# Start-up of the first mixer layer: constant loads moved earlier onto the sync queue, identity matmuls that keep the PE busy, and a regrouped input-projection loop

A Trainium2 kernel in Tile, reviewed for correctness before it was run.

## The reference

~~~python
import math
import jax
import jax.numpy as jnp
from jax import lax
import numpy as np
D_MODEL = 1024
BATCH = 1
SEQ = 256
DEPTH = 2
D_MIX = D_MODEL
RWKV_HEADS = 4
RWKV_HEAD_DIM = 64
D_RWKV = RWKV_HEADS * RWKV_HEAD_DIM
DECAY_LORA = 64
AAA_LORA = 64
MV_LORA = 32
GATE_LORA = 128
D_RWKV_SHIFT = 3 * D_RWKV + DECAY_LORA + AAA_LORA + GATE_LORA
W_DECAY_SCALE = 0.6065306597126334
GN_EPS = 64e-5
DIFF_HEADS = 4
DIFF_QK_DIM = 64
DIFF_V_DIM = 2 * DIFF_QK_DIM
D_DIFF_QK = DIFF_HEADS * 2 * DIFF_QK_DIM
D_DIFF = DIFF_HEADS * DIFF_V_DIM
ROT_DIM = DIFF_QK_DIM // 4
ROPE_THETA = 500000.0
Q_BLOCK = 128
SUBLN_EPS = 1e-5
POOL_WINDOWS = (2, 4, 8, 16)
POOL_GROUPS = len(POOL_WINDOWS)
POOL_GROUP_DIM = 64
D_POOL = POOL_GROUPS * POOL_GROUP_DIM
P_IN_FIRST = D_RWKV_SHIFT + 2 * D_DIFF_QK + D_DIFF + D_POOL
P_IN_REST = P_IN_FIRST + MV_LORA
D_FF = 3584
N_EXPERTS = 8
TOP_K = 2
NORM_EPS = 1e-6
N_DENSE = (DEPTH + 1) // 2
N_MOE = DEPTH // 2
kernel_name = 'hybrid_rwkv7_diffattn_pool_moe_encoder'
def split_cols(t, sizes):
    offs = np.cumsum([0] + list(sizes))
    return [t[..., int(offs[i]):int(offs[i + 1])] for i in range(len(sizes))]
def rmsnorm(x, g, eps=NORM_EPS):
    xf = x.astype(jnp.float32)
    y = xf * lax.rsqrt(jnp.mean(xf * xf, axis=-1, keepdims=True) + eps)
    return (y * g.astype(jnp.float32)).astype(x.dtype)
def centred_shift(u, mu):
    prev = jnp.pad(u[:, :-1], ((0, 0), (1, 0), (0, 0)))
    nxt = jnp.pad(u[:, 1:], ((0, 0), (0, 1), (0, 0)))
    return u + mu[0] * (prev - u) + mu[1] * (nxt - u)
def wkv7_scan(r, w, k, v, kk, a, reverse):
    bsz, _, h, n = r.shape
    def step(state, inp):
        r_t, w_t, k_t, v_t, kk_t, a_t = inp
        sa = jnp.einsum('bhvk,bhk->bhv', state, -kk_t)
        state = (state * w_t[:, :, None, :]
                 + sa[..., None] * (kk_t * a_t)[:, :, None, :]
                 + v_t[..., None] * k_t[:, :, None, :])
        return state, jnp.einsum('bhvk,bhk->bhv', state, r_t)
    xs = tuple(jnp.swapaxes(t, 0, 1) for t in (r, w, k, v, kk, a))
    s0 = jnp.zeros((bsz, h, n, n), jnp.float32)
    _, y = lax.scan(step, s0, xs, reverse=reverse)
    return jnp.swapaxes(y, 0, 1)
def rwkv7_mixer(u, v_down, v_first, tshift, decay_bias, decay_up, iclr_bias, iclr_up,
                gate_up, k_k, k_a, r_k, lnx_w, lnx_b, vres_bias, vres_up):
    f32 = jnp.float32
    bsz, seq, _ = u.shape
    us = centred_shift(u, tshift).astype(f32)
    r, k, v, xw, xa, xg = split_cols(us, (D_RWKV, D_RWKV, D_RWKV, DECAY_LORA, AAA_LORA, GATE_LORA))
    if v_first is None:
        v_first = v
    else:
        v = v + (v_first - v) * jax.nn.sigmoid(vres_bias + v_down.astype(f32) @ vres_up)
    g = jax.nn.sigmoid(xg) @ gate_up
    hs = (bsz, seq, RWKV_HEADS, RWKV_HEAD_DIM)
    kk = (k * k_k).reshape(hs)
    kk = kk * lax.rsqrt(jnp.maximum(jnp.sum(kk * kk, axis=-1, keepdims=True), 1e-24))
    rh = r.reshape(hs)
    vh = v.reshape(hs)
    ys = []
    bonuses = []
    for d in range(2):
        w = jnp.exp(-W_DECAY_SCALE * jax.nn.sigmoid(decay_bias[d] + jnp.tanh(xw) @ decay_up[d]))
        a = jax.nn.sigmoid(iclr_bias[d] + xa @ iclr_up[d])
        kd = (k * (1.0 + (a - 1.0) * k_a)).reshape(hs)
        ys.append(wkv7_scan(rh, w.reshape(hs), kd, vh, kk, a.reshape(hs), reverse=(d == 1)))
        bonuses.append(jnp.sum(rh * kd * r_k, axis=-1, keepdims=True) * vh)
    y = ys[0] + ys[1]
    mu = jnp.mean(y, axis=-1, keepdims=True)
    var = jnp.mean(jnp.square(y - mu), axis=-1, keepdims=True)
    y = ((y - mu) * lax.rsqrt(var + GN_EPS)).reshape(bsz, seq, D_RWKV) * lnx_w + lnx_b
    out = (y + (bonuses[0] + bonuses[1]).reshape(bsz, seq, D_RWKV)) * g
    return out.astype(u.dtype), v_first
def partial_rope(t, positions):
    half = ROT_DIM // 2
    inv_freq = jnp.power(ROPE_THETA, -(jnp.arange(half, dtype=jnp.float32) * 2.0 / ROT_DIM))
    ang = positions.astype(jnp.float32)[..., None] * inv_freq
    cos = jnp.cos(ang)[:, :, None, None, :]
    sin = jnp.sin(ang)[:, :, None, None, :]
    tf = t[..., :ROT_DIM].astype(jnp.float32)
    t1, t2 = tf[..., :half], tf[..., half:]
    rot = jnp.concatenate([t1 * cos - t2 * sin, t2 * cos + t1 * sin], axis=-1)
    return jnp.concatenate([rot.astype(t.dtype), t[..., ROT_DIM:]], axis=-1)
def diff_attention(q, k, v, positions, lambda_q, lambda_k, subln_w, lam_init):
    f32 = jnp.float32
    bsz, seq, _ = q.shape
    H, Dk, Dv = DIFF_HEADS, DIFF_QK_DIM, DIFF_V_DIM
    q = partial_rope(q.reshape(bsz, seq, H, 2, Dk), positions)
    k = partial_rope(k.reshape(bsz, seq, H, 2, Dk), positions)
    nb = seq // Q_BLOCK
    qb = q.reshape(bsz, nb, Q_BLOCK, H, 2, Dk).transpose(1, 0, 3, 4, 2, 5)
    kh = k.transpose(0, 2, 3, 1, 4)
    vh = v.reshape(bsz, seq, H, Dv).transpose(0, 2, 1, 3)
    lq = lambda_q.astype(f32)
    lk = lambda_k.astype(f32)
    lam = jnp.exp(jnp.sum(lq[0] * lk[0])) - jnp.exp(jnp.sum(lq[1] * lk[1])) + lam_init
    scale = DIFF_QK_DIM ** -0.5
    def block(q_blk):
        s = jnp.einsum('bhmqd,bhmkd->bhmqk', q_blk, kh).astype(f32) * scale
        p = jax.nn.softmax(s, axis=-1)
        attn = p[:, :, 0] - lam * p[:, :, 1]
        return jnp.einsum('bhqk,bhkd->bhqd', attn.astype(vh.dtype), vh)
    o = lax.map(block, qb)
    o = o.transpose(1, 0, 3, 2, 4).reshape(bsz, seq, H, Dv)
    o = rmsnorm(o, subln_w, SUBLN_EPS) * (1.0 - lam_init)
    return o.reshape(bsz, seq, D_DIFF)
def pool_mixer(u, pool_mix, pool_scale):
    f32 = jnp.float32
    bsz, seq, c = u.shape
    uf = u.astype(f32)
    csum = jnp.concatenate([jnp.zeros((bsz, 1, c), f32), jnp.cumsum(uf, axis=1)], axis=1)
    t = jnp.arange(seq)
    outs = []
    for g, w in enumerate(POOL_WINDOWS):
        sl = slice(g * POOL_GROUP_DIM, (g + 1) * POOL_GROUP_DIM)
        cs = csum[..., sl]
        lo = jnp.clip(t - w // 2, 0, seq)
        hi = jnp.clip(t + (w - w // 2), 0, seq)
        cnt = (hi - lo).astype(f32)[None, :, None]
        outs.append((cs[:, hi] - cs[:, lo]) / cnt - uf[..., sl])
    pooled = jnp.stack(outs, axis=2)
    mixed = jnp.einsum('bsgc,gcd->bsgd', pooled, pool_mix).reshape(bsz, seq, c)
    return (mixed * pool_scale).astype(u.dtype)
def swiglu(h, w_gate, w_up, w_down):
    return (jax.nn.silu(h @ w_gate) * (h @ w_up)) @ w_down
def moe_swiglu(h, router, w_gate, w_up, w_down):
    f32 = jnp.float32
    bsz, seq, d = h.shape
    t = h.reshape(-1, d)
    logits = (t @ router).astype(f32)
    top_val, top_idx = lax.top_k(logits, TOP_K)
    gates = jax.nn.softmax(top_val, axis=-1)
    combine = jnp.sum(jax.nn.one_hot(top_idx, N_EXPERTS, dtype=f32) * gates[..., None], axis=1)
    out = jnp.zeros((t.shape[0], d), f32)
    for e in range(N_EXPERTS):
        out = out + combine[:, e:e + 1] * swiglu(t, w_gate[e], w_up[e], w_down[e]).astype(f32)
    return out.reshape(bsz, seq, d).astype(h.dtype)
def setup_inputs(seed: int = 0) -> dict:
    key = jax.random.key(seed)
    ks = iter(jax.random.split(key, 48))
    f32 = jnp.float32
    L = DEPTH
    def nrm(shape, scale):
        return scale * jax.random.normal(next(ks), shape, f32)
    def gain(shape):
        return 1.0 + 0.1 * jax.random.normal(next(ks), shape, f32)
    def unif(shape, lo, hi):
        return jax.random.uniform(next(ks), shape, f32, lo, hi)
    x = jax.random.normal(next(ks), (BATCH, SEQ, D_MODEL), f32)
    offset = jax.random.randint(next(ks), (BATCH, 1), 0, SEQ, dtype=jnp.int32)
    positions = jnp.arange(SEQ, dtype=jnp.int32)[None, :] + offset
    return {
        'x': x,
        'positions': positions,
        'norm_mix': gain((L, D_MODEL)),
        'w_in_first': nrm((D_MODEL, P_IN_FIRST), D_MODEL ** -0.5),
        'w_in_rest': nrm((L - 1, D_MODEL, P_IN_REST), D_MODEL ** -0.5),
        'tshift': unif((L, 2, D_RWKV_SHIFT), 0.0, 0.5),
        'decay_bias': unif((L, 2, D_RWKV), -3.0, 3.0),
        'decay_up': nrm((L, 2, DECAY_LORA, D_RWKV), DECAY_LORA ** -0.5),
        'iclr_bias': nrm((L, 2, D_RWKV), 0.5),
        'iclr_up': nrm((L, 2, AAA_LORA, D_RWKV), AAA_LORA ** -0.5),
        'gate_up': nrm((L, GATE_LORA, D_RWKV), GATE_LORA ** -0.5),
        'k_k': gain((L, D_RWKV)),
        'k_a': gain((L, D_RWKV)),
        'r_k': nrm((L, RWKV_HEADS, RWKV_HEAD_DIM), 0.3),
        'lnx_w': gain((L, D_RWKV)),
        'lnx_b': nrm((L, D_RWKV), 0.02),
        'vres_bias': nrm((L - 1, D_RWKV), 0.5),
        'vres_up': nrm((L - 1, MV_LORA, D_RWKV), MV_LORA ** -0.5),
        'lambda_q': nrm((L, 2, DIFF_QK_DIM), 0.1),
        'lambda_k': nrm((L, 2, DIFF_QK_DIM), 0.1),
        'subln_w': gain((L, DIFF_V_DIM)),
        'pool_mix': nrm((L, POOL_GROUPS, POOL_GROUP_DIM, POOL_GROUP_DIM), POOL_GROUP_DIM ** -0.5),
        'pool_scale': gain((L, D_POOL)),
        'w_out': nrm((L, D_MIX, D_MODEL), D_MIX ** -0.5),
        'norm_ffn': gain((L, D_MODEL)),
        'ffn_gate': nrm((N_DENSE, D_MODEL, D_FF), D_MODEL ** -0.5),
        'ffn_up': nrm((N_DENSE, D_MODEL, D_FF), D_MODEL ** -0.5),
        'ffn_down': nrm((N_DENSE, D_FF, D_MODEL), D_FF ** -0.5),
        'router': nrm((N_MOE, D_MODEL, N_EXPERTS), D_MODEL ** -0.5),
        'exp_gate': nrm((N_MOE, N_EXPERTS, D_MODEL, D_FF), D_MODEL ** -0.5),
        'exp_up': nrm((N_MOE, N_EXPERTS, D_MODEL, D_FF), D_MODEL ** -0.5),
        'exp_down': nrm((N_MOE, N_EXPERTS, D_FF, D_MODEL), D_FF ** -0.5),
        'norm_out': gain((D_MODEL,)),
    }
def reference(x, positions, norm_mix, w_in_first, w_in_rest, tshift, decay_bias, decay_up,
              iclr_bias, iclr_up, gate_up, k_k, k_a, r_k, lnx_w, lnx_b, vres_bias, vres_up,
              lambda_q, lambda_k, subln_w, pool_mix, pool_scale, w_out, norm_ffn,
              ffn_gate, ffn_up, ffn_down, router, exp_gate, exp_up, exp_down, norm_out):
    v_first = None
    for l in range(DEPTH):
        h = rmsnorm(x, norm_mix[l])
        if l == 0:
            proj = h @ w_in_first
            u_rwkv, q, k, v, u_pool = split_cols(proj, (D_RWKV_SHIFT, D_DIFF_QK, D_DIFF_QK, D_DIFF, D_POOL))
            v_down, vb, vu = None, None, None
        else:
            proj = h @ w_in_rest[l - 1]
            u_rwkv, v_down, q, k, v, u_pool = split_cols(
                proj, (D_RWKV_SHIFT, MV_LORA, D_DIFF_QK, D_DIFF_QK, D_DIFF, D_POOL))
            vb, vu = vres_bias[l - 1], vres_up[l - 1]
        y_a, v_first = rwkv7_mixer(u_rwkv, v_down, v_first, tshift[l], decay_bias[l], decay_up[l],
                                   iclr_bias[l], iclr_up[l], gate_up[l], k_k[l], k_a[l], r_k[l],
                                   lnx_w[l], lnx_b[l], vb, vu)
        lam_init = 0.8 - 0.6 * math.exp(-0.3 * l)
        y_b = diff_attention(q, k, v, positions, lambda_q[l], lambda_k[l], subln_w[l], lam_init)
        y_c = pool_mixer(u_pool, pool_mix[l], pool_scale[l])
        x = x + jnp.concatenate([y_a, y_b, y_c], axis=-1) @ w_out[l]
        h = rmsnorm(x, norm_ffn[l])
        if l % 2 == 0:
            i = l // 2
            x = x + swiglu(h, ffn_gate[i], ffn_up[i], ffn_down[i])
        else:
            i = l // 2
            x = x + moe_swiglu(h, router[i], exp_gate[i], exp_up[i], exp_down[i])
    return rmsnorm(x, norm_out)
_drawn_inputs = setup_inputs
def setup_inputs(seed=0):
    import zlib
    import numpy as np
    out = dict(_drawn_inputs(seed))
    spreads = {}
    factors = {'lnx_b': 5.041}
    for name, (base, spread) in spreads.items():
        noise = np.random.default_rng([zlib.crc32(name.encode()), seed]).standard_normal(out[name].shape)
        drawn = base * np.exp(spread * noise) if base else spread * noise
        out[name] = jnp.asarray(drawn.astype(out[name].dtype))
    for name, factor in factors.items():
        out[name] = (out[name] * factor).astype(out[name].dtype)
    return out
~~~

## The kernel before

This version passed the check below.

Parts that the change does not touch are left out, as marked.

~~~python
import math
from contextlib import ExitStack, contextmanager, nullcontext
import concourse.bass as bass
import concourse.tile as tile
from concourse import mybir
F32 = mybir.dt.float32
F32R = mybir.dt.float32r
I32 = mybir.dt.int32
AF = mybir.ActivationFunctionType
ALU = mybir.AluOpType
AX = mybir.AxisListType
PSUM = bass.MemoryType.PSUM
T, D, DEPTH, DFF, NE = 256, 1024, 2, 3584, 8
KD = D // 128
H, N = 4, 64
CH = 64
NC = T // CH
WDS = 0.6065306597126334
WINDOWS = (2, 4, 8, 16)
POOL_PAD = 8
ROW_MIX, ROW_FFN, ROW_SHIFT, ROW_DEC, ROW_ICL = 0, 16, 32, 64, 72
ROW_KK, ROW_KA, ROW_RK, ROW_VB, ROW_PS = 80, 84, 88, 92, 94
ROW_OUT = 98
ROW_P = 106
NROWS = 107
C_MSK, C_LVL = 0, 256
C_BLK = C_LVL + 320
C_FREQ = C_BLK + 128
C_CNT = C_FREQ + 16
C_W = C_CNT + 512
C_ID = C_W
C_IOTA, C_LT = C_W + 128, C_W + 256
C_ALL = C_W + 320
def shape_consts():
# ... lines 35 to 54 left out
    c[:, C_FREQ:C_FREQ + 16] = np.tile(
# ... lines 56 to 64 left out
MIX = (("us", 2048, 1), ("lora", 1024, 1), ("lnw", 512, 1), ("qT", 1024, 1), ("kT", 2048, 1), ("BKt", 2048, 1), ("pooled", 512, 1),
       ("pmix", 256, 1), ("zt", 256, 1), ("t2k", 512, 4), ("aT", 512, 2), ("at", 256, 2), ("s1k", 256, 2), ("wv", 1088, 1),
       ("AR", 2048, 1), ("bkuv", 2048, 1), ("qk", 1024, 1), ("ysq", 512, 1), ("gw", 512, 1), ("kk", 512, 1), ("yc", 512, 1),
       ("w4", 1024, 6))
XSPLIT = 2
NAHEAD = 1
FIXED = 2
SEQ = (0, 2, 1, 3, 4, 5, 6, 7)
SLOTS = ("r0 r1 r2 r3 gh0 gl0 r17 r18 r19 r5 msilu mah mal r9 r10 r11 r12 r13 r14 r6 r7 gh1 gl1 whi0 whi1 wlo0 wlo1 myh myl y r8").split()
EPOOL = (0, 1, 2, 4)
LOADS = ("r17 r18 r19 r5 own own msilu mah mal r9 r10 r11 r14 r6 r7 r12 r13 gh1a gh1b gl1a gl1b own myh myl r8 "
         "ya yb own r3").split()
CYCLE = ("r17 r19 r18 r1 r2 r0 r5 own own r9 r10 r11 r14 r6 r7 r12 r13 gh1a gh1b gl1a gl1b own myh myl r8 ya yb own r3").split()
LAT = [1400, 3600, 1400, 4900, 3100, 1400, 400, 300, 1600, 200, 1400, 800, 1200, 9400, 400, 200, 3300, 600, 3400, 600, 7600, 800, 3400, 4500, 2600, 300, 600]
SHACT = (0, 2, 3, 4, 6)
RK = 4
POOLW = (5, 6, 9, 12, 13, 14, 16, 22, 23)
CHAIN = (0, 1, 3, 5, 2, 4)
FILL = (3, 5, 2, 1, 0, 4)
GSTEP, GATES = 4, 1
GC0 = 2
WARM = (7, 5)
SILU, TURN, TURNED = 0, 2, 1
ZPOOL = ((0, 0), (0, 1))
LAST = (0, 0, 0)
class K:
    def __init__(self, tc, ctx, A, out, dbg=None, stop=None):
# ... lines 92 to 94 left out
        self.cp = ctx.enter_context(tc.tile_pool(name="const", bufs=1))
        self.ring = ctx.enter_context(tc.tile_pool(name="ring", bufs=1))
# ... lines 97 to 107 left out
    def bank(self, tag="pa"):
        self.n += 1
        return self.ps.tile([128, 512], F32, tag=tag, name=f"ps{self.n}", bufs=self.banks[tag])
    def psum(self, name, **banks):
        self.banks = banks
        self.ps = self.tc.tile_pool(name=name, bufs=1, space=PSUM, reuse_waits="tile")
# ... lines 114 to 119 left out
    def banks4(self):
        return [self.bank(t) for t in (("pa",) * 4 if "pa" in self.banks else ("pq", "pq", "at", "at"))]
    def dump(self, name, ap):
        if self.dbg is not None and name in self.dbg:
            self.nc.sync.dma_start(self.dbg[name], ap)
    RC = 1024
    def slot(self, tag, dt, own, extra):
# ... lines 127 to 130 left out
        if i % (own + extra) >= extra:
            return self.ring.tile([128, self.RC], dt, tag=tag, name=f"{tag}{self.n}", bufs=own)
        if self.pre.get(tag):
            return self.pre[tag].pop(0)
        return self.ring2.tile([128, self.RC], dt, tag=tag + "x", name=f"{tag}x{self.n}", bufs=extra)
    def raw_slot(self):
# ... lines 137 to 140 left out
        else:
# ... lines 142 to 145 left out
            raw = tag and self.ring2.tile([128, self.RC], F32, tag=tag, name=f"{tag}_{self.n}")
        if raw is None:
            raw = self.slot("raw", F32, 4, self.xraw)
        return raw
    def plain(self, src, a, b):
        raw = self.raw_slot()[:, :a * b].rearrange("p (a b) -> p a b", a=a)
        with self.tc.issue_after(self.load) if self.load else nullcontext():
            self.load = self.nc.sync.dma_start(raw, src).ins
        return raw
    def wload(self, src, a, b, pad=None):
# ... lines 156 to 159 left out
        if pad:
            nc.gpsimd.memset(raw[:, :a * pad], 0.0)
            nc.sync.dma_start(raw[:, :a * pad].rearrange("p (a b) -> p a b", a=a)[:, :, :b], src)
            b = pad
        else:
            with self.tc.issue_after(self.load) if self.load else nullcontext():
                ld = nc.sync.dma_start(raw[:, :a * b].rearrange("p (a b) -> p a b", a=a), src)
            self.load = ld.ins
        with self.tc.issue_after(self.hi_after) if self.hi_after else nullcontext():
            w1 = nc.scalar.copy(hi[:, :a * b], raw[:, :a * b])
        self.w1 = w1.ins
        early = self.early.pop(0) if self.early else None
        if self.wn is not None:
            early = nc.gpsimd if self.wn in POOLW else None
            self.wn += 1
# ... lines 175 to 182 left out
    def behind_split(self):
        with self.tc.issue_after(self.split[0]), self.tc.issue_after(self.split[1]):
            yield
    def mm(self, out, lhsT, rhs, start, stop, skip_group_check=False):
        n, m = rhs.free_size(), lhsT.free_size()
        passes = 1.0 if rhs.dtype == F32R else 4.0
        share = {32: 0.3, 64: 0.55}.get(m, 1.0)
        self.t += max(n, 64 if passes == 4 else 256) * passes / 2.4 * share
        self.nc.tensor.matmul(out, lhsT, rhs, start=start, stop=stop, skip_group_check=skip_group_check)
    def tr(self, out, in_, ident):
        self.t += 107.0
        self.nc.tensor.transpose(out, in_, ident)
    def weave(self, chain, fill):
        live = [[g, self.t, i] for i, gs in enumerate((chain, fill)) for g in gs]
        used = [0.0, 0.0]
        while live:
# ... lines 199 to 205 left out
            for e in ready:
# ... lines 207 to 213 left out
                used[e[2]] += self.t - t0
                if lat is not None:
                    e[1] = self.t + lat
                    break
# ... lines 218 to 223 left out
            if not any(e[2] for e in live if e[1] <= self.t):
                used = [max(used)] * 2 if used[0] > used[1] else used
    def mm3(self, out, xh, xl, wh, wl, start, stop, w_stationary):
        nc = self.nc
        if w_stationary:
            seq = ((wh, xh), (wh, xl), (wl, xh))
        else:
            seq = ((xh, wh), (xh, wl), (xl, wh))
        for i, (l, r) in enumerate(seq):
            self.mm(out, l, r, start=start and i == 0, stop=stop and i == 2, skip_group_check=True)
    def later(self):
        return self.tc.issue_after(self.pow)
    def setup_x(self, P):
        nc, A, cp, mc = self.nc, self.A, self.cp, self.mc
        x = self.x = cp.tile([128, 2, D], F32, name="x")
        self.ident = cp.tile([128, 128], F32, name="ident")
        nc.sync.dma_start(self.ident, A["consts"][:, C_ID:C_ID + 128])
        self.v = cp.tile([128, NROWS], F32, name="vecs")
        dv = self.dv = cp.tile([128, 64], F32, name="dvecs")
        nc.vector.memset(dv[:, 43:59], -0.5)
        nc.vector.memset(dv[:, 42:43], -math.log(2.0))
        xv = A["x"][0].rearrange("(a p) d -> p a d", p=128)
        rows = P.tile([NROWS, 128], F32, name="rows", tag="at", bufs=2)
        nc.sync.dma_start(rows, A["rows"])
        for a in range(2):
            nc.sync.dma_start(x[:, a], xv[:, a])
        pb = self.bank("pr")
        self.tr(pb[:, :NROWS], rows, self.ident[:NROWS, :NROWS])
        nc.vector.tensor_copy(self.v, pb[:, :NROWS])
    def setup(self, P):
        nc, A, cp, mc, v, dv = self.nc, self.A, self.cp, self.mc, self.v, self.dv
        self.Z = mc.tile([128, 3, 2, 2, 128], F32, name="Z")
        self.vfirst = mc.tile([128, 2, 256], F32, name="vfirst")
        mc.tile([128, 4096], F32, name="G0", tag="G")
        self.rst = mc.tile([128, 256], F32, name="rst")
        c = self.c = mc.tile([128, C_W], F32, name="consts")
        self.rks, tmp = mc.tile([128, 4, 2], F32, name="rksel"), self.dtmp
        self.nlam = mc.tile([128, 2], F32, name="nlam")
        self.sin, self.cos = (mc.tile([128, 2, 8], F32, name=n) for n in ("sin", "cos"))
        mc.tile([128, 16], F32, name="mcpad")
        nc.scalar.dma_start(c, A["consts"][:, :C_W])
        self.c2 = cp.tile([128, C_ALL - C_IOTA], F32, name="consts2")
        nc.scalar.dma_start(self.c2, A["consts"][:, C_IOTA:])
        sh = v[:, ROW_SHIFT:ROW_SHIFT + 32].rearrange("p (l i k) -> p l i k", l=2, i=2)
        self.tmp = tmp
        t2 = tmp.rearrange("p (l k) -> p l k", l=2)
        nc.vector.tensor_add(t2, sh[:, :, 0], sh[:, :, 1])
        nc.vector.tensor_scalar(dv[:, 0:16], tmp, -1.0, 1.0, op0=ALU.mult, op1=ALU.add)
        nc.vector.tensor_scalar(dv[:, 16:32], v[:, ROW_DEC:ROW_DEC + 16], 0.5, None, op0=ALU.mult)
        nc.vector.tensor_scalar(dv[:, 32:36], v[:, ROW_KA:ROW_KA + 4], -1.0, 2.0, op0=ALU.mult, op1=ALU.add)
        nc.vector.tensor_scalar(dv[:, 36:40], v[:, ROW_RK:ROW_RK + 4], 0.5, None, op0=ALU.mult)
        nc.vector.tensor_scalar(dv[:, 40:42], v[:, ROW_VB:ROW_VB + 2], 0.5, None, op0=ALU.mult)
        rks = self.rks
        for i in range(4):
            nc.vector.tensor_scalar(rks[:, i, :], c[:, C_BLK:C_BLK + 128:64], dv[:, 36 + i:37 + i], None, op0=ALU.mult)
        with self.later():
            nc.gpsimd.memset(self.Z, 0.0)
        nc.vector.memset(self.rst, 1.0)
        nc.vector.memset(self.rst.rearrange("p (c t) -> p c t", t=64)[:, :, 0:1], 0.0)
        nc.vector.tensor_reduce(self.i4, self.ident.rearrange("p (g t) -> p t g", t=32), axis=AX.X, op=ALU.add)
    def setup2(self, sp):
        nc, A, cp, c = self.nc, self.A, self.mc, self.c
        q = nc.scalar
        lq = sp.tile([128, 256], F32, name="lamq", tag="s1k", bufs=2)
        lk = sp.tile([128, 256], F32, name="lamk", tag="s1k", bufs=2)
        for t_, nm in ((lq, "lambda_q"), (lk, "lambda_k")):
            q.dma_start(t_, bass.AP(tensor=A[nm].tensor, offset=A[nm].offset, ap=[[0, 128], [1, 256]]))
        nc.vector.tensor_mul(lq, lq, lk)
        ls = sp.tile([128, 4], F32, name="lams")
        nc.vector.tensor_reduce(ls, lq.rearrange("p (a b) -> p a b", b=64), axis=AX.X, op=ALU.add)
        nc.scalar.activation(ls, ls, AF.Exp)
        nl = self.nlam
# ... lines 296 to 299 left out
        pi = sp.tile([128, 2], I32, name="posi")
        q.dma_start(pi, A["positions"].rearrange("b (a p) -> p (b a)", p=128))
        pf = sp.tile([128, 2], F32, name="posf")
        nc.vector.tensor_copy(pf, pi)
        ang = sp.tile([128, 16], F32, name="ang")
        for a in range(2):
            nc.vector.tensor_scalar(ang[:, a * 8:a * 8 + 8], c[:, C_FREQ:C_FREQ + 8], pf[:, a:a + 1], None, op0=ALU.mult)
        n_ = self.tmp
        MAGIC = 1.5 * 2 ** 23
        nc.vector.tensor_scalar(n_, ang, 1.0 / (2 * math.pi), MAGIC, op0=ALU.mult, op1=ALU.add)
        nc.vector.tensor_scalar(n_, n_, -MAGIC, None, op0=ALU.add)
        c1 = 6.28125
        c2 = 0.0019350051879882812
        c3 = 2 * math.pi - c1 - c2
        for cc in (c1, c2, c3):
            nc.vector.scalar_tensor_tensor(ang, n_, -cc, ang, op0=ALU.mult, op1=ALU.add)
        nc.vector.tensor_scalar(ang, ang, 3.1415925, -3.1415925, op0=ALU.min, op1=ALU.max)
        f = lambda t_: t_.rearrange("p a b -> p (a b)")
        nc.scalar.activation(f(self.sin), ang, AF.Sin)
        self.sin2 = nc.scalar.activation(ang, ang, AF.Sin, scale=0.5).ins
        nc.vector.tensor_mul(ang, ang, ang)
        nc.vector.tensor_scalar(f(self.cos), ang, -2.0, 1.0, op0=ALU.mult, op1=ALU.add)
    def rsqrt(self, out, in_, mul, add, n):
        nc = self.nc
        self.pre_pow = nc.vector.tensor_scalar(out, in_, mul, add, op0=ALU.mult, op1=ALU.add).ins
        self.pow = nc.gpsimd.tensor_tensor(out, out, self.dv[:, 43:43 + n], op=ALU.pow).ins
    def norm_start(self, row, hT):
        self.nrow, self.nT = row, hT
        self.ss = self.cp.tile([128, 2], F32, name="nss", tag="nss", bufs=2)
        self.r = self.cp.tile([128, 2], F32, name="nr", tag="nr", bufs=2)
# ... lines 330 to 332 left out
    def norm_part(self, halves, banks):
        nc = self.nc
        hh, hl = self.nT
        n = len(halves) * 128
        t = slice(halves[0] * 128, halves[0] * 128 + n)
        bs = [self.bank(tag) for tag in banks]
        for m, a in enumerate(halves):
            for k in range(KD):
                self.tr(bs[k // 2][:, (k % 2) * n + m * 128:(k % 2) * n + m * 128 + 128], self.x[:, a, k * 128:k * 128 + 128], self.ident)
        def each(q, f):
            for j in range(2):
                k = 2 * q + j
                f(k, bs[q][:, j * n:j * n + n], self.v[:, self.nrow + k:self.nrow + k + 1])
        def hi(k, b, g):
            self.hi = nc.scalar.activation(hh[:, k, t], b, AF.Copy, scale=g).ins
        def lo(k, b, g):
            nc.vector.scalar_tensor_tensor(hl[:, k, t], b, g, hh[:, k, t].bitcast(F32), op0=ALU.mult, op1=ALU.subtract)
        if len(halves) == 1:
            for q in range(4):
# ... lines 352 to 357 left out
    def finish_x(self, parts, acc, half, sq):
        nc = self.nc
        lo = []
        for a in range(2):
            for n_, f in enumerate(parts):
                f(a)
                if a and n_ == len(parts) - 2:
                    lo.append(half(0))
                    if sq:
# ... lines 367 to 378 left out
    def rstd_rows(self, bank, R):
        b = self.bank(bank)
        for a in range(2):
            self.mm(b[:, a * 128:a * 128 + 128], self.r[:, a:a + 1].to_broadcast([128, 128]), self.ident, start=True, stop=True)
        self.nc.scalar.copy(R, b[:, :T])
        return R
    def route_half(self, a, lt, xT, banks):
        nc = self.nc
        t = slice(a * 128, a * 128 + 128)
        for k4 in range(2):
            b = self.bank(banks[k4])
            for j in range(4):
                k = k4 * 4 + j
                self.tr(b[:, j * 128:j * 128 + 128], self.x[:, a, k * 128:k * 128 + 128], self.ident)
            dst, src = xT[:, 4 * k4:4 * k4 + 4, t], b.rearrange("p (k t) -> p k t", k=4)
            if a and k4:
                nc.vector.tensor_copy(dst, src)
            else:
                self.hi = nc.scalar.copy(dst, src).ins
        def logits(q):
            for k in range(0 if q else KD):
                self.mm(lt[32 * (k % 4):32 * (k % 4) + 32, t], self.rt[:, k], xT[:, k, t], start=a == 0 and k < 4, stop=a == 1 and k >= 4,
                        skip_group_check=True)
        return logits
    def mixer(self, l, P):
        nc, A = self.nc, self.A
        F = self.flags = set()
        for tag, n, bufs in MIX:
            P.tile([128, n], F32, name=tag, tag=tag, bufs=bufs)
        if l == 0:
            self.setup_x(P)
            self.norm_start(ROW_MIX, self.mix_T())
            ws = []
# ... lines 412 to 416 left out
            first = self.split[0]
            with self.tc.issue_after(first):
                for a in range(2):
                    self.stat(a, P.tile([128, D], F32, name="nsq", tag="us"))
        else:
            ws = []
            self.lg = self.cp.tile([128, 2, NE], F32, name="lg")
            self.vup = P.tile([32, 256], F32, name="vup", tag="at", bufs=2)
            with self.later():
                nc.gpsimd.dma_start(self.vup, A["vres_up"][l - 1])
        v, dv = self.v, self.dv
        hh, hl = self.nT
        win = A["w_in_first"] if l == 0 else A["w_in_rest"][0]
        wk = win.rearrange("(k p) c -> p k c", p=128)
        us = P.tile([128, 8, T], F32, name="us", tag="us")
        lora = P.tile([128, 2, 2, 256], F32, name="lora", tag="lora")
        pa = self.banks4()
        forder = (6, 7, 2, 3, 0, 1, 4, 5)
        for k in range(KD):
            wh, wl = ws.pop(0) if ws else self.wload(wk[:, k:k + 1, 0:1024], 1, 1024)
            for n_, f in enumerate(forder):
                b = pa[n_ // 2][:, (n_ % 2) * 256:(n_ % 2) * 256 + 256]
                self.mm3(b, hh[:, k], hl[:, k], wh[:, 0, f * 128:f * 128 + 128], wl[:, 0, f * 128:f * 128 + 128],
                         k == 0 and n_ % 2 == 0, k == KD - 1, True)
            if k == RK:
                R = self.R = self.rstd_rows("pr", P.tile([128, T], F32, name="R", tag="pooled"))
            if k == 3:
                if l == 0:
                    with self.tc.issue_after(first):
                        self.setup(P)
                        self.setup2(P)
                with self.tc.issue_after(self.split[0] if l else self.sin2):
                    nc.scalar.activation(P.tile([128, 2], F32, name="tanh"), dv[:, :2], AF.Tanh)
# ... lines 450 to 452 left out
        if l == 0:
            kT = P.tile([128, 2, 1024], F32R, name="kTs", tag="kT")
            self.spare = {n: [P.tile([128, 1024], F32R, name=t_ + "s", tag=t_), kT[:, i_]]
                          for i_, (n, t_) in enumerate((("whi", "qk"), ("wlo", "qT")))}
        if l > 0:
            self.ahead.append(self.wload(wk[:, :, 1024:1056], KD, 32, pad=128))
        self.ahead.append(self.wload(wk[:, 0:4, o_q + 1536:o_q + 1792], 4, 256))
        u = self.mc.tile([128, 8, T], F32, name="u", tag="G")
        def shifted(f, eng):
            b = u[:, forder.index(f)]
            i = l * 8 + f
            m0 = v[:, ROW_SHIFT + l * 16 + f:ROW_SHIFT + l * 16 + f + 1]
            m1 = v[:, ROW_SHIFT + l * 16 + 8 + f:ROW_SHIFT + l * 16 + 8 + f + 1]
            if eng is nc.scalar:
                nc.scalar.activation(us[:, f], b, AF.Copy, scale=dv[:, i:i + 1])
            else:
                eng.tensor_scalar(us[:, f], b, dv[:, i:i + 1], None, op0=ALU.mult)
            nc.vector.scalar_tensor_tensor(us[:, f, 1:], b[:, :T - 1], m0, us[:, f, 1:], op0=ALU.mult, op1=ALU.add)
            nc.vector.scalar_tensor_tensor(us[:, f, :T - 1], b[:, 1:], m1, us[:, f, :T - 1], op0=ALU.mult, op1=ALU.add)
        for n_ in range(4):
            nc.vector.tensor_mul(u[:, 2 * n_:2 * n_ + 2], pa[n_].rearrange("p (f t) -> p f t", f=2),
                                 R[:, None, :].to_broadcast([128, 2, T]))
            for f in ((6,), (2, 3), (), (0, 1, 4, 5, 7))[n_]:
# ... lines 476 to 479 left out
        S = self.S = {}
# ... lines 481 to 483 left out
        fill = [self.qk_post(l, P), self.attn(l, P, 0), self.attn(l, P, 1), self.attn_out(l, P),
                self.proj(l, P, hh, hl, wk), self.out_rest(l, P)]
        self.weave([chain[i] for i in CHAIN], [fill[i] for i in FILL])
        self.dump(f"xm{l}", self.x)
    def mix_T(self):
        return [self.mc.tile([128, KD, T], F32R, name=f"hT_{n}", tag=f"hT_{n}") for n in "hl"]
    def w4(self, P, nm):
        return P.tile([128, 1024], F32, tag="w4", name=nm, bufs=6)
    @staticmethod
    def swp(ap):
        return ap.rearrange("p (x a t) -> p x a t", a=2, t=64)[:, :, ::-1, :]
    def rwkv(self, l, P, _):
        nc, A, F, S = self.nc, self.A, self.flags, self.S
        c, v, dv, ident = self.c, self.v, self.dv, self.ident
        w4 = lambda nm: self.w4(P, nm)
        us = S["us"]
        r_, k_ = us[:, 0:2], us[:, 2:4]
        lora = S["lora"]
        with self.later():
            nc.gpsimd.memset(lora, 0.0)
        nc.sync.dma_start(lora[0:64, 0], A["decay_up"][l].rearrange("i a c -> a i c"))
        nc.sync.dma_start(lora[64:128, 1], A["iclr_up"][l].rearrange("i a c -> a i c"))
        yield LAT[0]
        nc.scalar.activation(us[0:64, 6], us[0:64, 6], AF.Tanh)
        cs = w4("cs").rearrange("p (d h t) -> p d h t", d=2, h=2)
        ta = w4("ta").rearrange("p (d h t) -> p d h t", d=2, h=2)
        for n_, (dst, off) in enumerate(((cs, 16), (ta, 24))):
            for d in range(2):
                b = self.bank("pr")
                for hp in range(2):
                    self.mm(b[:, hp * 256:hp * 256 + 256], lora[:, n_, d, hp * 128:hp * 128 + 128], us[:, 6], start=True, stop=True)
                for hp in range(2):
                    i = off + (l * 2 + d) * 2 + hp
                    nc.scalar.activation(dst[:, d, hp], b[:, hp * 256:hp * 256 + 256], AF.Tanh, scale=0.5, bias=dv[:, i:i + 1])
        kk = P.tile([128, 2, 256], F32, name="kk", tag="kk")
        kkf = kk.rearrange("p a b -> p (a b)")
# ... lines 520 to 524 left out
        W = P.tile([128, 2, 8, 65], F32, name="Wd", tag="wv")
# ... lines 526 to 535 left out
        rn = P.tile([128, 8], F32, name="rn")
        nc.vector.tensor_scalar(rn, b[:, :8], 1e-24, None, op0=ALU.max)
        nc.gpsimd.tensor_tensor(rn, rn, dv[:, 43:51], op=ALU.pow)
        rb = ksq[:, 512:1024].rearrange("p (a n) -> p a n", n=64)
        nc.vector.tensor_copy(rb, rn[:, :, None].to_broadcast([128, 8, 64]))
        IW = w4("IW").rearrange("p (d c t) -> p d c t", d=2, c=8)
        rst = self.rst
        for d in range(2):
# ... lines 544 to 550 left out
            nc.scalar.activation(IW[:, d].rearrange("p c t -> p (c t)"), cs[:, d].rearrange("p h t -> p (h t)"), AF.Exp,
                                 scale=-1.0, bias=dv[:, 42:43])
        yield LAT[2]
        b = self.bank("pr")
        for hp in range(2):
            for a in range(2):
                self.tr(b[:, hp * 256 + a * 128:hp * 256 + a * 128 + 128], ksq[:, 512 + (a * 2 + hp) * 128:512 + (a * 2 + hp) * 128 + 128], ident)
        nc.vector.tensor_mul(kkf, kkf, b)
        AR = S["AR"] = P.tile([128, 2, 8, 2, 64], F32, name="AR", tag="AR")
        BK = S["BK"] = P.tile([128, 2, 2, 2, 256], F32, name="BK", tag="bkuv")
# ... lines 561 to 565 left out
        for d in range(2):
            for hp in range(2):
                i = l * 2 + hp
                nc.scalar.activation(kd[:, d, hp], ta[:, d, hp], AF.Identity, scale=v[:, ROW_KA + i:ROW_KA + i + 1],
                                     bias=dv[:, 32 + i:33 + i])
            nc.vector.tensor_mul(AR[:, d, :, 0], kk8, W[:, d, :, d:64 + d])
            nc.gpsimd.tensor_mul(AR[:, d, :, 1], r8, W[:, d, :, 1 - d:65 - d])
# ... lines 573 to 584 left out
        wcx = S["wcx"] = P.tile([128, 3, 4], F32, name="wcx")
# ... lines 586 to 597 left out
        for a in range(2):
            for hp in range(2):
                self.mm(bbk[:, a * 4 + hp * 2:a * 4 + hp * 2 + 2], rkd[:, hp * 256 + a * 128:hp * 256 + a * 128 + 128],
                        self.rks[:, l * 2 + hp], start=True, stop=True)
        S["bon"] = P.tile([128, 8], F32, name="bon")
        nc.vector.tensor_copy(S["bon"], bbk[:, :8])
        F.add("bon")
    def rwkv_inv(self, l, P, d):
        nc, F, S, c, ident = self.nc, self.flags, self.S, self.c, self.ident
        while f"ops{d}" not in F:
            yield None
        yield (LAT[24] + LAT[25] * d)
        AR, BK = S["AR"], S["BK"]
        if "G" not in S:
            S["G"] = self.mc.tile([128, 2, 4, 4, 128], F32, name="G", tag="G")
# ... lines 613 to 630 left out
        F.add(f"gram{d}")
        f3 = lambda ap: ap.rearrange("p (g t) -> p g t", t=32)
        def new(lev):
            t_ = self.w4(P, f"inv{d}{lev}")
            X, Y, T_, S_ = (t_[:, 256 * i:256 * i + 256] for i in range(4))
            m = c[:, C_LVL + lev * 64 + d * 32:C_LVL + lev * 64 + d * 32 + 32]
# ... lines 637 to 644 left out
        X, Y, T_, S_ = new(0)
# ... lines 646 to 649 left out
        for lev in range(1, 5):
# ... lines 651 to 660 left out
            T_, S_ = Tn, Sn
# ... lines 662 to 690 left out
    def rwkv_v(self, l, P):
        nc, A, F, S, ident = self.nc, self.A, self.flags, self.S, self.ident
        us = S["us"]
        gup = P.tile([128, 256], F32, name="gup", tag="zt")
        with self.later():
            nc.gpsimd.dma_start(gup, A["gate_up"][l])
        lw = P.tile([128, 2, 256], F32, name="lnw", tag="lnw")
# ... lines 698 to 702 left out
        BK = S["BK"]
        BKt = S["BKt"] = P.tile([128, 2, 2, 4, 128], F32, name="BKt", tag="BKt")
# ... lines 705 to 711 left out
        vs = P.tile([128, 2, 256], F32, name="vs", tag="yc")
        nc.gpsimd.tensor_copy(self.swp(vs.rearrange("p h t -> p (h t)")),
                              us[:, 4:6].rearrange("p h (x a t) -> p (h x) a t", a=2, t=64))
        sg = P.tile([128, 256], F32, name="sg", tag="s1k", bufs=2)
        nc.scalar.activation(us[:, 7], us[:, 7], AF.Tanh, scale=0.5)
        nc.gpsimd.tensor_scalar(self.swp(sg), us[:, 7].rearrange("p (x a t) -> p x a t", a=2, t=64), 0.5, 0.5, op0=ALU.mult, op1=ALU.add)
        UV = S["UV"] = P.tile([128, 4, 2, 256], F32, name="UV", tag="bkuv")
# ... lines 719 to 723 left out
        vtok = P.tile([128, 2, 4, 64], F32, name="vtok", tag="lora")
# ... lines 725 to 736 left out
        gw = S["gw"] = P.tile([128, 2, 256], F32, name="gw", tag="gw")
        gb = S["gb"] = P.tile([128, 2, 256], F32, name="gb", tag="kk")
# ... lines 739 to 745 left out
    def rwkv_chain(self, l, P):
# ... lines 747 to 762 left out
        for st in range(4):
# ... lines 764 to 780 left out
            Xs = P.tile([128, 256], F32, name="Xs", tag="s1k", bufs=2)
# ... lines 782 to 794 left out
            if st < 3:
# ... lines 796 to 804 left out
                if st:
                    src = P.tile([128, 4, 64], F32, name="zn", tag="s1k", bufs=2)
# ... lines 807 to 813 left out
                if st < 2:
                    zt = P.tile([128, 4, 64], F32, name="zt", tag="zt")
# ... lines 816 to 827 left out
        sm = P.tile([128, 8], F32, name="gsm")
        nc.vector.tensor_reduce(sm, yv, axis=AX.X, op=ALU.add)
        nc.vector.tensor_scalar(sm, sm, 1.0 / 64, None, op0=ALU.mult)
        yc = P.tile([128, 2, 256], F32, name="yc", tag="yc")
        ycv = yc.rearrange("p a (h n) -> p (a h) n", n=64)
        nc.vector.tensor_sub(ycv, yv, sm[:, :, None].to_broadcast([128, 8, 64]))
        ysq = P.tile([128, 2, 256], F32, name="ysq", tag="ysq")
        nc.scalar.activation(ysq, yc, AF.Square)
        sv = P.tile([128, 8], F32, name="gsv")
# ... lines 837 to 860 left out
    def outproj(self, l, P, ks, first, last):
# ... lines 862 to 883 left out
        if last:
            self.wn = None
            if l == 0:
                sq = P.tile([128, D], F32, name="nsq", tag="us")
                fT = self.mc.tile([128, 2, KD, T], F32R, name="fT", tag="G")
# ... lines 889 to 891 left out
            else:
                self.norm_start(None, None)
                xT = self.mc.tile([128, KD, T], F32, name="xT", tag="G")
                rt = P.tile([128, 512], F32, name="router", tag="gw")
# ... lines 896 to 915 left out
    def vres(self, l, P, us, hh, hl, wk):
# ... lines 917 to 921 left out
        vdT = P.tile([32, 256], F32, name="vdT", tag="at", bufs=2)
# ... lines 923 to 928 left out
        sg = P.tile([128, 2, 256], F32, name="vsig", tag="ysq")
        for hp in range(2):
            nc.scalar.activation(sg[:, hp], b[:, hp * 256:hp * 256 + 256], AF.Tanh, scale=0.5, bias=self.dv[:, 40 + hp:41 + hp])
        df = P.tile([128, 2, 256], F32, name="vdf", tag="gw")
# ... lines 933 to 937 left out
    def proj(self, l, P, hh, hl, wk):
        nc, A, F, S, c = self.nc, self.A, self.flags, self.S, self.c
        o_q = 1024 if l == 0 else 1056
        pmix = P.tile([128, 2, 128], F32, name="pmix", tag="pmix")
# ... lines 942 to 946 left out
        sub = S["sub"] = P.tile([128, 128], F32, name="subw")
# ... lines 948 to 961 left out
        self.S["up"] = up = P.tile([128, 3, 2, T + 2 * POOL_PAD], F32, name="up", tag="BKt")
# ... lines 963 to 978 left out
        for nm, off in (("q", o_q), ("k", o_q + 512)):
# ... lines 980 to 982 left out
            t_ = S[nm] = P.tile([128, 2, 8, 64], F32, name=nm, tag="qk")
# ... lines 984 to 987 left out
        vv = P.tile([128, 2, 512], F32, name="vv", tag="wv")
# ... lines 989 to 1004 left out
    def pooling(self, l, P):
# ... lines 1006 to 1008 left out
        PW = T + 2 * POOL_PAD
        up, s2, s4 = (S["up"][:, i] for i in range(3))
        s8 = s2[:, 1]
        pd = S["pd"] = P.tile([128, 2, T], F32, name="pooled", tag="pooled")
# ... lines 1013 to 1023 left out
    def qk_post(self, l, P):
        nc, F, S, ident = self.nc, self.flags, self.S, self.ident
        for nm in ("q", "k"):
# ... lines 1027 to 1030 left out
            rp = P.tile([128, 4, 2, 8, 8], F32, name="rope", tag="t2k", bufs=4)
# ... lines 1032 to 1040 left out
            if nm == "q":
                tT = P.tile([128, 4, T], F32, name="qT", tag="qT")
            else:
                tT = P.tile([128, 2, 4, T], F32, name="kT", tag="kT")
# ... lines 1045 to 1058 left out
    def abank(self):
        S = self.S
        S["nb"] = S.get("nb", 0) + 1
        return self.bank("pq" if "yT" in S and S["nb"] % 2 else "at")
    def attn(self, l, P, par):
# ... lines 1064 to 1067 left out
        if "os" not in S:
            S["os"] = P.tile([128, 2, 4, 128], F32, name="os", tag="qk")
            S["rr"] = P.tile([128, 4, 2], F32, name="attr")
        os_, rr = S["os"], S["rr"]
        yield LAT[17]
        for h in (par, par + 2):
            mx = P.tile([128, 2, 2], F32, name="mx", bufs=2)
            sm = P.tile([128, 2, 2], F32, name="smx", bufs=2)
            prs = []
            for m in range(2):
# ... lines 1078 to 1082 left out
                pr = P.tile([128, 2, T], F32, name="pr", tag="t2k", bufs=4)
# ... lines 1084 to 1088 left out
            q_ = P.tile([128, 2], F32, name="lamr", bufs=2)
# ... lines 1090 to 1092 left out
            for a in range(2):
                at = P.tile([128, T], F32, name="at", tag="at", bufs=2)
# ... lines 1095 to 1097 left out
            aT = P.tile([128, 2, T], F32, name="aT", tag="aT", bufs=2)
# ... lines 1099 to 1116 left out
    def attn_out(self, l, P):
        nc, F, S, ident = self.nc, self.flags, self.S, self.ident
        li = 0.8 - 0.6 * math.exp(-0.3 * l)
        ss = P.tile([128, 2, 4], F32, name="oss")
        for h2 in range(2):
# ... lines 1122 to 1128 left out
            osq = P.tile([128, 2, 2, 128], F32, name="osq", tag="t2k", bufs=4)
            nc.gpsimd.tensor_mul(osq, os_[:, :, hs], os_[:, :, hs])
            nc.vector.tensor_reduce(ss[:, :, hs], osq, axis=AX.X, op=ALU.add)
            sh = P.tile([128, 2, 2], F32, name="osr", bufs=2)
# ... lines 1133 to 1157 left out
    def ffn(self, l, P):
# ... lines 1159 to 1163 left out
        R = []
        NB = DFF // 512
        self.extend_ring(P, 4, 2)
        def gateup(c0):
            bs = [self.bank() for _ in range(4)]
            ah = P.tile([128, 4, T], F32R, name="ah", bufs=2)
            al = P.tile([128, 4, T], F32R, name="al", bufs=2)
            for k2 in range(KD // 2):
# ... lines 1172 to 1178 left out
                if not R and k2 == 1:
                    R.append(self.rstd_rows("pr", P.tile([128, T], F32, name="R")))
            for f in range(4):
                gu = P.tile([128, 2, T], F32, name="gu", bufs=2)
                sl = P.tile([128, T], F32, name="silu", bufs=2)
# ... lines 1184 to 1190 left out
        def down(c0, ah, al, last=False):
# ... lines 1192 to 1207 left out
            self.finish_x([lambda a, f=f: part(f, a, ws[f]) for f in range(4)], acc,
                          lambda a: self.norm_part((a,), (("pa",) * 4, ("pr", "pr", "pa", "pa"))[a]),
                          lambda: P.tile([128, D], F32, name="nsq"))
# ... lines 1211 to 1219 left out
    def moe(self, l, P):
# ... lines 1221 to 1224 left out
        tri = P.tile([128, 128], F32, name="tri")
        one = P.tile([128, 1], F32, name="one")
        order = P.tile([128, 16], F32, name="order")
        orderi = P.tile([128, 8], I32, name="orderi")
        t8 = lambda nm: P.tile([128, 2, NE], F32, name=nm)
        t1 = lambda nm: P.tile([128, 2], F32, name=nm)
# ... lines 1231 to 1233 left out
        cnt = P.tile([128, 1], F32, name="cnt")
        cnti = P.tile([128, 1], I32, name="cnti")
        pm = lambda: P.tile([128, 2, 2, 128], F32R, name="Pm", bufs=2)
        pt = lambda: P.tile([128, 2, T], F32R, name="PT", bufs=2)
        gx = lambda nm: P.tile([128, KD, 256], F32R, name=nm, tag=nm)
        PM, PT = {0: pm()}, {0: pt()}
        pm(), pt()
        sl = {}
        def slots(*names):
            for n in names:
                if n[0] in "gy":
                    t_ = P.tile([128, KD * T], F32, name=n, tag=n)
                    sl[n + "a"], sl[n + "b"] = t_[:, :1024], t_[:, 1024:]
                elif n[0] == "w":
                    sl[n] = P.tile([128, 1024], F32R, name=n, tag=n[:3] + "x", bufs=XSPLIT)
                else:
                    sl[n] = P.tile([128, 1024], F32, name=n, tag=n)
# ... lines 1251 to 1264 left out
        NB = DFF // 512
# ... lines 1266 to 1278 left out
        def part_x(k2):
            xh, xl = P.tile([128, 2, 2, 256], F32R, name="xp", tag="xp").rearrange("p n a d -> n p a d")
# ... lines 1281 to 1284 left out
        x0 = [[P.tile([128, D], F32R, name=f"x{n}{a}", tag=("xp r0", "r1 r2")[a].split()[n]) for a in range(2)] for n in range(2)]
# ... lines 1286 to 1292 left out
        for n_ in range(len(ahead), XSPLIT + 3):
# ... lines 1294 to 1296 left out
            if n_ == 3:
                with self.tc.issue_after(self.w1):
                    for a in range(2):
                        self.stat(a, P.tile([128, D], F32, name="nsq", tag="gh0"))
# ... lines 1301 to 1303 left out
        cmp = P.tile([128, 2, NE, 2 * NE], F32, name="cmp", tag="PT", bufs=2)
# ... lines 1305 to 1337 left out
        def turns():
            M = NE - FIXED
# ... lines 1340 to 1353 left out
            Q = tri[:, 2 * M * M:3 * M * M]
# ... lines 1355 to 1359 left out
            Q = Q.rearrange("p (q e) -> p q e", e=M)
# ... lines 1361 to 1377 left out
        def two(nm, dt):
            if nm not in pairs or pairs[nm][2] != dt:
                pairs[nm] = [P.tile([128, 2, 512], dt, name=nm, tag=nm), 0, dt]
# ... lines 1381 to 1383 left out
        y = P.tile([128, 2, D], F32, name="y", tag="y")
        RS = {}
        posq, cmbq = e1, e2
        def run(places, first):
# ... lines 1388 to 1406 left out
            def onehot_T(e2_):
# ... lines 1408 to 1415 left out
                RS[e2_] = P.tile([128, 2], F32, name="rs", bufs=2)
# ... lines 1417 to 1421 left out
            def gather(e2_):
# ... lines 1423 to 1426 left out
                if few(2 * e2_):
                    gs = P.tile([128, KD, 256], F32, name="gs", tag=f"gl{e2_ % 2}")[:, :, 0:64]
                    gh = P.tile([128, 2, KD, 128], F32R, name="gf", tag=f"gh{e2_ % 2}")
# ... lines 1430 to 1518 left out
            def combine_few(e, acc):
                ys = P.tile([128, D], F32, name="mys", tag="myh")[:, 0:512]
# ... lines 1521 to 1567 left out
            def combine(e, acc):
                yh = P.tile([128, D], F32R, name="myh", tag="myh")
                yl = P.tile([128, D], F32R, name="myl", tag="myl")
# ... lines 1571 to 1592 left out
            G = {}
# ... lines 1594 to 1602 left out
            for n_, (e, c0) in enumerate(seq):
# ... lines 1604 to 1621 left out
                if (e, c0) == (NE - 1, GC0):
                    st["g"] = P.tile([128, 2, D], F32, name="gb", tag="gl0")
# ... lines 1624 to 1653 left out
    def final(self, P, y, gb):
        nc = self.nc
        o = P.tile([128, 2, D], F32, name="o", tag="gh0")
        ov = self.out[0].rearrange("(a p) d -> p a d", p=128)
        ss = P.tile([128, 2, 2], F32, name="oss", bufs=2)
# ... lines 1659 to 1674 left out
    def build(self):
        nc, tc, cp = self.nc, self.tc, self.cp
        mixers = ExitStack()
        mc = self.mc = mixers.enter_context(tc.tile_pool(name="mixc", bufs=1))
        self.i4, self.dtmp = mc.tile([128, 32], F32, name="i4"), mc.tile([128, 16], F32, name="dtmp")
        for l in range(DEPTH):
            with tc.tile_pool(name=f"mix{l}", bufs=1, reuse_waits="tile") as P, self.psum(f"pm{l}", pq=2, at=2, pr=3, py=1):
# ... lines 1682 to 1687 left out
            with tc.tile_pool(name=f"ffn{l}", bufs=1, reuse_waits="tile") as P:
# ... lines 1689 to 1697 left out
_ROWS = ['norm_mix', 'norm_ffn', 'tshift', 'decay_bias', 'iclr_bias', 'k_k', 'k_a', 'r_k', 'vres_bias', 'pool_scale',
         'norm_out']
_INS = ['x', 'positions', 'w_in_first', 'w_in_rest', 'decay_up', 'iclr_up', 'gate_up', 'lnx_w', 'lnx_b', 'vres_up',
# ... lines 1701 to 1713 left out
def kernel(**inputs):
# ... lines 1715 to 1718 left out
    for name, a in dram_arrays(inputs).items():
        arrays[f"in_{name}"] = a
        A[name] = nc.dram_tensor(f"in_{name}", a.shape, mybir.dt.from_np(a.dtype), kind="ExternalInput").ap()
    out = nc.dram_tensor("out_0", (1, T, D), F32, kind="ExternalOutput").ap()
# ... lines 1723 to 1727 left out
~~~

## The change

The start of layer 0 is to run with less waiting. Tile creation and constant loads are split out of `setup` and `setup2` into `setup_tiles` and `setup_loads`, so the loads go out on the sync queue right after the first weight loads. A few identity matmuls into an otherwise idle PSUM bank keep the PE clock up before the projection begins. The projection loop now does all high-part weight products of a k-slice before the low-part ones, so the PE can start before the low split is ready.

~~~diff
--- before.py
+++ after.py
@@ -246,25 +246,39 @@
         rows = P.tile([NROWS, 128], F32, name="rows", tag="at", bufs=2)
         nc.sync.dma_start(rows, A["rows"])
         for a in range(2):
             nc.sync.dma_start(x[:, a], xv[:, a])
+        self.idle = self.bank("py")
+        self.keep_warm(7)
         pb = self.bank("pr")
         self.tr(pb[:, :NROWS], rows, self.ident[:NROWS, :NROWS])
         nc.vector.tensor_copy(self.v, pb[:, :NROWS])
-    def setup(self, P):
-        nc, A, cp, mc, v, dv = self.nc, self.A, self.cp, self.mc, self.v, self.dv
+    def keep_warm(self, n):
+        for _ in range(n):
+            self.mm(self.idle[:, :128], self.ident, self.ident, start=True, stop=True)
+    def setup_tiles(self, sp):
+        cp, mc = self.cp, self.mc
         self.Z = mc.tile([128, 3, 2, 2, 128], F32, name="Z")
         self.vfirst = mc.tile([128, 2, 256], F32, name="vfirst")
         mc.tile([128, 4096], F32, name="G0", tag="G")
         self.rst = mc.tile([128, 256], F32, name="rst")
         c = self.c = mc.tile([128, C_W], F32, name="consts")
-        self.rks, tmp = mc.tile([128, 4, 2], F32, name="rksel"), self.dtmp
+        self.rks = mc.tile([128, 4, 2], F32, name="rksel")
         self.nlam = mc.tile([128, 2], F32, name="nlam")
         self.sin, self.cos = (mc.tile([128, 2, 8], F32, name=n) for n in ("sin", "cos"))
         mc.tile([128, 16], F32, name="mcpad")
-        nc.scalar.dma_start(c, A["consts"][:, :C_W])
         self.c2 = cp.tile([128, C_ALL - C_IOTA], F32, name="consts2")
-        nc.scalar.dma_start(self.c2, A["consts"][:, C_IOTA:])
+        self.lq, self.lk = (sp.tile([128, 256], F32, name=n, tag="s1k", bufs=2) for n in ("lamq", "lamk"))
+        self.pi = sp.tile([128, 2], I32, name="posi")
+    def setup_loads(self):
+        nc, A = self.nc, self.A
+        nc.sync.dma_start(self.c, A["consts"][:, :C_W])
+        for t_, nm in ((self.lq, "lambda_q"), (self.lk, "lambda_k")):
+            nc.sync.dma_start(t_, bass.AP(tensor=A[nm].tensor, offset=A[nm].offset, ap=[[0, 128], [1, 256]]))
+        nc.sync.dma_start(self.pi, A["positions"].rearrange("b (a p) -> p (b a)", p=128))
+        nc.sync.dma_start(self.c2, A["consts"][:, C_IOTA:])
+    def setup(self, P):
+        nc, v, dv, c, tmp = self.nc, self.v, self.dv, self.c, self.dtmp
         sh = v[:, ROW_SHIFT:ROW_SHIFT + 32].rearrange("p (l i k) -> p l i k", l=2, i=2)
         self.tmp = tmp
         t2 = tmp.rearrange("p (l k) -> p l k", l=2)
         nc.vector.tensor_add(t2, sh[:, :, 0], sh[:, :, 1])
@@ -281,14 +295,9 @@
         nc.vector.memset(self.rst, 1.0)
         nc.vector.memset(self.rst.rearrange("p (c t) -> p c t", t=64)[:, :, 0:1], 0.0)
         nc.vector.tensor_reduce(self.i4, self.ident.rearrange("p (g t) -> p t g", t=32), axis=AX.X, op=ALU.add)
     def setup2(self, sp):
-        nc, A, cp, c = self.nc, self.A, self.mc, self.c
-        q = nc.scalar
-        lq = sp.tile([128, 256], F32, name="lamq", tag="s1k", bufs=2)
-        lk = sp.tile([128, 256], F32, name="lamk", tag="s1k", bufs=2)
-        for t_, nm in ((lq, "lambda_q"), (lk, "lambda_k")):
-            q.dma_start(t_, bass.AP(tensor=A[nm].tensor, offset=A[nm].offset, ap=[[0, 128], [1, 256]]))
+        nc, c, lq, lk = self.nc, self.c, self.lq, self.lk
         nc.vector.tensor_mul(lq, lq, lk)
         ls = sp.tile([128, 4], F32, name="lams")
         nc.vector.tensor_reduce(ls, lq.rearrange("p (a b) -> p a b", b=64), axis=AX.X, op=ALU.add)
         nc.scalar.activation(ls, ls, AF.Exp)
@@ -296,12 +305,10 @@
         for l in range(DEPTH):
             li = 0.8 - 0.6 * math.exp(-0.3 * l)
             nc.vector.tensor_scalar(nl[:, l:l + 1], ls[:, 2 * l + 1:2 * l + 2], ls[:, 2 * l:2 * l + 1], -li,
                                     op0=ALU.subtract, op1=ALU.add)
-        pi = sp.tile([128, 2], I32, name="posi")
-        q.dma_start(pi, A["positions"].rearrange("b (a p) -> p (b a)", p=128))
         pf = sp.tile([128, 2], F32, name="posf")
-        nc.vector.tensor_copy(pf, pi)
+        nc.vector.tensor_copy(pf, self.pi)
         ang = sp.tile([128, 16], F32, name="ang")
         for a in range(2):
             nc.vector.tensor_scalar(ang[:, a * 8:a * 8 + 8], c[:, C_FREQ:C_FREQ + 8], pf[:, a:a + 1], None, op0=ALU.mult)
         n_ = self.tmp
@@ -407,14 +414,17 @@
             P.tile([128, n], F32, name=tag, tag=tag, bufs=bufs)
         if l == 0:
             self.setup_x(P)
             self.norm_start(ROW_MIX, self.mix_T())
+            self.setup_tiles(P)
             ws = []
             part = self.norm_part((0, 1), ("pq", "pq", "at", "at"))
             for q in range(4):
                 part(q)
                 if q % 2:
                     ws.append(self.wload(A["w_in_first"].rearrange("(k p) c -> p k c", p=128)[:, q // 2:q // 2 + 1, 0:1024], 1, 1024))
+            self.setup_loads()
+            self.keep_warm(6)
             first = self.split[0]
             with self.tc.issue_after(first):
                 for a in range(2):
                     self.stat(a, P.tile([128, D], F32, name="nsq", tag="us"))
@@ -433,12 +443,14 @@
         pa = self.banks4()
         forder = (6, 7, 2, 3, 0, 1, 4, 5)
         for k in range(KD):
             wh, wl = ws.pop(0) if ws else self.wload(wk[:, k:k + 1, 0:1024], 1, 1024)
-            for n_, f in enumerate(forder):
-                b = pa[n_ // 2][:, (n_ % 2) * 256:(n_ % 2) * 256 + 256]
-                self.mm3(b, hh[:, k], hl[:, k], wh[:, 0, f * 128:f * 128 + 128], wl[:, 0, f * 128:f * 128 + 128],
-                         k == 0 and n_ % 2 == 0, k == KD - 1, True)
+            for w, hs in ((wh, (hh, hl)), (wl, (hh,))):
+                for n_, f in enumerate(forder):
+                    b = pa[n_ // 2][:, (n_ % 2) * 256:(n_ % 2) * 256 + 256]
+                    for h in hs:
+                        self.mm(b, w[:, 0, f * 128:f * 128 + 128], h[:, k], start=k == 0 and n_ % 2 == 0 and w is wh and h is hh,
+                                stop=k == KD - 1 and w is wl, skip_group_check=True)
             if k == RK:
                 R = self.R = self.rstd_rows("pr", P.tile([128, T], F32, name="R", tag="pooled"))
             if k == 3:
                 if l == 0:
~~~

## The check

The check is the build for the chip, then a run in the instruction-level simulator with its race detector on. The run must end, and the outputs must be finite and agree with the reference within bounds. The ways it can end:

A. it passes
B. a data race: two accesses to the same memory (SBUF, PSUM or DRAM) that nothing orders, a PSUM bank conflict among them
C. a semaphore race: a wait that different increments can meet, or an increment or clear that is not ordered with a wait and can change what the wait sees
D. deadlock or hang: instructions wait on each other for ever, whether the build finds the cycle, the simulator stops, or the run times out
E. NaN or inf turns up in an output or on the way
F. wrong values: finite, but they differ from the reference by more than the check allows
G. a read of memory that was never written or still holds another tile's data, or an access out of bounds
H. the build refuses the kernel: no space, an operand or instruction that the hardware rules do not allow, or a check of the builder such as low-precision accumulation
I. the chip stops the program with an error

## The review, before the run

**Projection loop, PSUM flags.** This is the riskiest edit, since two 256-column groups share each bank.
- The old `mm3` order per region was (wh,hh), (wh,hl), (wl,hh). The new nesting keeps that order for every region, so the fp32 sums round as before.
- `start` is true only for k=0, even `n_`, `w is wh`, `h is hh`. That is one start per bank, four in all.
- For bank 0 the sequence is: n_=0 hh clears the bits and writes columns 0–255, then n_=0 hl adds. n_=1 hh finds clear bits and overwrites columns 256–511, then n_=1 hl adds. The wl pass adds to both.
- No second start lands in a bank whose group is open. The PSUM page of the Trainium skill gives this idiom for groups with disjoint columns.
- `stop` falls once per region, on the wl product at k=7. `skip_group_check=True` is kept.
- The `is` tests are sound: `w` and `h` are bound from tuples holding those very objects, and `hh` and `hl` are two tiles from `mix_T`.
- Operands are unchanged: the stationary is `w[:, 0, f*128:…]` and the moving operand is `h[:, k]`.

**Weight slots.** Each k still finishes with `wh` and `wl` before the next k in program order. `wh` has its last use earlier and `wl` is needed later, so the ring is asked for no more than before. No cycle appears.

**Idle bank.** `self.bank("py")` runs inside `pm0`, where `py=1` is declared; 2+2+3+1 is 8 banks, unchanged.
- All 13 writes are PE matmuls with `start=True, stop=True`, and nothing reads them.
- Between `keep_warm(7)` and `keep_warm(6)` the code takes only `pr`, `pq` and `at` banks, so no later `py` tile displaces a live one.
- The layer's next `py` tile waits for its slot only on these 13 matmuls, whose operands need nothing but the `ident` DMA.
- Stale written-bits in columns 0–127 are no new hazard. Layer 1 takes its banks after the layer 0 FFN, so the `py` user must already start its own groups.
- `free_size()` on a whole tile was already used with `self.ident` as rhs in `rstd_rows`.
- `self.t` only shifts by a constant before `weave`, which measures relative to it.

**Setup tiles.** The visible `mc` order is unchanged: i4, dtmp, hT tiles, Z, vfirst, G0, rst, consts, rksel, nlam, sin, cos, mcpad. `posi` and `consts2` move earlier but keep their sizes, so space is the same.

`lamq` and `lamk` fill both `s1k` slots from an earlier point. The next visible `s1k` writer is `sg` in `rwkv_v`, run from `weave` after `setup2`. Both slots are therefore freed by `setup2`'s own work, and nothing in `setup2` needs a third.

**Loads.** Each of `c`, `lq`, `lk`, `pi` and `c2` is written by one sync DMA before any reader in program order. `setup` reads `c`, `setup2` reads `lq`, `lk`, `self.pi` and `c`, and Tile orders DMA before reader.
- The loads lost their `issue_after(first)`, which was only placement.
- They wait on no slot held by the weight stream, so they cannot block the sync queue by such a slot wait. The `issue_after(self.load)` chain of later weight loads points at an earlier DMA on the same queue.
- Plain copies on SP and ACT are both hardware-generated, so the access patterns remain legal.

**Names.** `setup` rebinds `v, dv, c, tmp`, and `tmp` is still `self.dtmp`. `self.tmp` is set before `setup2` uses it. The dropped `A`, `cp`, `mc` and `q` are not used in the remaining lines. `setup_tiles` runs before `setup_loads`, and `first = self.split[0]` is still taken after `norm_part`.

**Numerics.** Nothing that reaches the output changes value or order of accumulation.

**Least trusted place.** The `py` bank's user in the left-out `rwkv_chain`, and the early hold on `s1k`. Both close on the visible code.

Chances: A 91%, B 2%, C 1%, D 2%, E 0.5%, F 1%, G 1%, H 1%, I 0.5%.

Forecast: A

## The result

The version passed the check. It also gave the right result on a Trainium2 chip.

## Which parts matter

Each of these was run through the same check:

- the change without its part at lines 285 to 303 (from `nc, A, cp, c = self.nc, self.A, self.mc, self.c`) of the kernel before: passed the check

## Why

The version passed the simulator check and gave the right result on a Trainium2 chip. The points below are those where the change could most easily have gone wrong.

**Accumulation flags in the regrouped loop.** Each of the four banks in `pa` holds two 256-column sums, and their products now interleave. The condition `start=k == 0 and n_ % 2 == 0 and w is wh and h is hh` is true once per bank. The Trainium skill's PSUM page states that a starting matmul clears the written-bits of the whole bank in the quadrants it writes, while the data stays.

At k=0 the even region's first product clears the bank's bits and writes its own columns, and its `hl` product adds. The odd region's first product has no start, finds clear bits and overwrites, and its `hl` product adds. The `wl` pass then adds to both regions.

Three small slips would have broken this (not run).
- Without `h is hh`, the `hl` product would start again and replace the `hh` product.
- Without `w is wh`, the even region's `wl` product would clear the bank's bits. Both regions would then lose their high-part products of k=0.
- Without `n_ % 2 == 0`, the odd region's start would clear the even region's bits, and the even region's later `wl` product would overwrite its sum.

**Order of the products.** The old `mm3` call, with its last argument `True`, ran `((wh, xh), (wh, xl), (wl, xh))`. The new nesting `((wh, (hh, hl)), (wl, (hh,)))` gives every region the same three products in the same order. Only the interleaving between regions differs.

**The warm-up bank.** `self.idle = self.bank("py")` uses a bank that `self.psum(f"pm{l}", pq=2, at=2, pr=3, py=1)` already declares, so the count stays at eight. All 13 matmuls write columns 0–127, and no printed line reads them. Their operand `self.ident` is loaded by a DMA earlier in `setup_x`, so Tile has a recorded write to wait for. Taking a `py` tile between the two `keep_warm` calls would have asked for the one slot while `self.idle` was still to be written. The printed code there takes only `pr`, `pq` and `at`.

**Early tiles and loads.** `self.lq` and `self.lk` fill both `s1k` slots. They are written in `setup_loads` and last read in `setup2`. The later `s1k` tiles that are printed, such as `sg` and `Xs`, belong to generators that `weave` runs afterwards. The tiles `c`, `pi` and `c2` also get their one DMA write before any printed read in code order. If `setup_loads()` had been placed after the call to `setup`, the reads of `c` would have come before its write (not run).

The run without the part at lines 285 to 303 bears on this. There `setup2` keeps its own `lq`, `lk` and `pi`, loaded on the scalar queue, while the early copies are still made. Four tiles then pass through the two `s1k` slots, and the check still passed. Reading the early copies is therefore not what makes the version right, and in that run the early pair, which nothing printed reads, did not block the slots.

**Not settled.** No run isolates the warm-up matmuls, the loop regrouping or the move of the `c` and `c2` loads. The first accumulation flag of the later `py` user is in left-out lines; the pass shows only that it lives with the written-bits that the warm-up leaves. No timing is shown, so it stays open whether the PE clock was in fact kept up.

## On a chip

A simulator pass leaves open whether the 13 small matmuls raise the PE clock in time: the Trainium skill's TensorE page describes a free-running activity window of about 3.4 µs, so this depends on when they land. The values were right in the chip run that is reported; no chip time is shown.

## The review in hindsight

The forecast was right. The step that decided it was the trace of one bank through k=0, which found that "No second start lands in a bank whose group is open". The count of eight banks and the check of which banks are taken between the two `keep_warm` calls closed the other serious risk.

One step was weaker than it sounded. On the loads, "They wait on no slot held by the weight stream, so they cannot block the sync queue by such a slot wait" was stated without naming each destination. The printed code supports it: `c` and `c2` are single tiles of `mc` and `cp`, `lq` and `lk` use `s1k`, and `posi` has a tile of its own, so none is a weight-ring tile. The remark that the later `py` user "must already start its own groups" is an inference about left-out lines, which the pass is consistent with.

## What to carry to other kernels

When a matmul loop is reordered over regions that use disjoint columns of the same quadrants of a PSUM bank and whose groups are open together, list the products of one bank in issue order and check that exactly one start falls there, before any other write of those groups (unless the region is memset to 0 first and no matmul has a start). Check as well that each region still gets its products in the same order. When loads are moved earlier, follow each tile from first write to last read, and count how many tiles of its tag want a slot in that span. For a scratch bank of throwaway matmuls, check that it is in the bank count and, where its tag has one buffer, that no other tile of the tag is wanted between its uses.
